# A change to a kernel

A Trainium2 kernel in Tile for eight cores. Each change is traced through the code before it is run; then its result is given, and at the end why.

## The inputs

From the reference program:

~~~python
D_MODEL = 1024
BATCH = 1
SEQ = 512
DEPTH = 2
GRID_W = 64
CTX_LEN = 256
EPS = 1e-6
N_Q_HEADS = 8
N_KV_HEADS = 2
HEAD_DIM = 64
Q_PER_KV = N_Q_HEADS // N_KV_HEADS
ATTN_WIDTH = N_Q_HEADS * HEAD_DIM
KV_WIDTH = N_KV_HEADS * HEAD_DIM
Q_BLOCK = 128
ROPE_THETA = 10000.0
POOL_WINDOWS = (2, 4, 8, 16)
POOL_GROUP = 128
POOL_WIDTH = POOL_GROUP * len(POOL_WINDOWS)
SG_GROUPS = 4
SG_GROUP_WIDTH = 128
SG_CHUNK = 128
SG_WIDTH = SG_GROUPS * SG_GROUP_WIDTH
CONV_WIDTH = 512
CONV_K = 3
EVEN_IN = ATTN_WIDTH + 2 * KV_WIDTH + POOL_WIDTH
ODD_IN = 2 * SG_WIDTH + 3 * CONV_WIDTH
MIX_WIDTH = ATTN_WIDTH + POOL_WIDTH
N_GROUPS = 4
EXPERTS_PER_GROUP = 4
N_EXPERTS = N_GROUPS * EXPERTS_PER_GROUP
TOP_K = 2
D_EXPERT = 256
kernel_name = 'hybrid_diffusion_attn_pool_sgmlp_conv_hmoe'
~~~

The reference program's inputs, by name, type and shape, before any split over the cores:

~~~text
x: bfloat16 [1, 512, 1024]
c: bfloat16 [1, 1024]
ctx: bfloat16 [1, 256, 1024]
c_ctx: bfloat16 [1024]
mod_w: bfloat16 [2, 1024, 6144]
mod_b: bfloat16 [2, 6144]
norm1_g: bfloat16 [2, 1024]
norm2_g: bfloat16 [2, 1024]
even_w_in: bfloat16 [1, 1024, 1280]
q_gain: bfloat16 [1, 64]
k_gain: bfloat16 [1, 64]
pool_w: bfloat16 [1, 4, 128, 128]
pool_scale: bfloat16 [1, 512]
even_w_out: bfloat16 [1, 1024, 1024]
odd_w_in: bfloat16 [1, 1024, 2560]
sg_gain: bfloat16 [1, 4, 128]
sg_w: bfloat16 [1, 4, 128, 128]
sg_b: bfloat16 [1, 4, 128]
conv_w: bfloat16 [1, 3, 1, 512]
odd_w_out: bfloat16 [1, 1024, 1024]
router_g_w: bfloat16 [2, 1024, 4]
router_g_b: bfloat16 [2, 4]
router_e_w: bfloat16 [2, 1024, 16]
router_e_b: bfloat16 [2, 16]
w_gate: bfloat16 [2, 16, 1024, 256]
w_up: bfloat16 [2, 16, 1024, 256]
w_down: bfloat16 [2, 16, 256, 1024]
~~~

## The kernel

This version passes the check below. Parts that the changes do not touch are left out, as marked.

~~~python
import numpy as np
import ml_dtypes
import concourse.bass as bass
from concourse import mybir
from concourse.kernels.custom_comms import mesh
AF = mybir.ActivationFunctionType
ALU = mybir.AluOpType
AX = mybir.AxisListType
BF = mybir.dt.bfloat16
F32 = mybir.dt.float32
G = [list(range(8))]
EPS = 1e-6
LNEXP = "natural_log_exp_and_others"
SILU = "silu_and_others"
def input_shard_spec():
    r = ("core_a", "core_b", "hbm")
    return {
        "ctx": (None, r, None),
        "w_gate": (None, r, None, None),
        "w_up": (None, r, None, None),
        "w_down": (None, r, None, None),
    }
def _consts():
    ident = np.eye(128)
# ... lines 25 to 60 left out
def kernel(tc, ins, outs):
    nc = tc.nc
    V, S, P, T, SY = nc.vector, nc.scalar, nc.gpsimd, nc.tensor, nc.sync
# ... lines 64 to 70 left out
    def sb(name, bufs=1):
        cm = tc.sbuf_pool(name=name, bufs=bufs)
        return cm
    with sb("main") as mp, nc.allow_low_precision("bf16 intermediates"), nc.allow_non_contiguous_dma("small tables"):
        S.preload_act_table_set(LNEXP)
        pid = SY.partition_id()
        pidA = S.partition_id()
        pidV = V.partition_id()
        def tile(shape, dt, name, bufs=None):
            if name[:2] in ("e0", "e1"):
                name = "e" + name[2:]
            return mp.tile(shape, dt, name=name, tag=name, **({} if bufs is None else {"bufs": bufs}))
        ET = mybir.EngineType
        sp_order = tc.manual_schedule(engines={ET.SP, ET.PE, ET.Activation, ET.DVE})
        sp_order.__enter__()
        chain = []
        DEPTH = 5
        RING = 13
        gates = {}
        pending_gate = []
        def gate(name):
            pending_gate.append(name)
        def open_gate(name, inst):
            for i in gates.get(name, ()):
                tc.add_manual_dep(i, inst.ins.name, mybir.DependencyInfo(mybir.DependencyClass.Sync, mybir.DependencyReason.DATA), reason="weights behind an exchange")
        def wload(out_ap, in_ap):
            i = SY.dma_start(out=out_ap, in_=in_ap).ins
            if len(chain) >= DEPTH:
                tc.add_manual_dep(i, chain[-DEPTH].name, mybir.DependencyInfo(mybir.DependencyClass.Sync, mybir.DependencyReason.DATA), reason="bounded DMA queue")
            chain.append(i)
            while pending_gate:
                gates.setdefault(pending_gate.pop(), []).append(i)
        def wload_k(out_t, in_ap, n=2):
            src = in_ap.rearrange("(k p) n -> p k n", p=128)
            for k in range(0, 8, n):
                wload(out_t[:, k : k + n, :], src[:, k : k + n, :])
        def wslot(name, k=8):
            return mp.tile([128, k, 4096 // k], BF, name=name, tag="wring", bufs=RING)
# ... lines 109 to 112 left out
        def bank(tag, shape, dt, name):
            return pspool.tile(shape, dt, name=name, tag=tag)
        def pair(tag, name):
            return pspool.tile([128, 2, 512], F32, name=name, tag=tag)
        def warm(n, cols=256, tag="W"):
            wt = bank(tag, [128, 512], F32, "warm")
            for _ in range(2 * n):
                T.matmul(wt[:, 0:cols], lhsT=wz[:, 0:128], rhs=wz[:, 0:cols], start=True, stop=True)
        warm(7)
        xr = mp.tile([112, 1024], BF, name="xr", tag="e_yr0")
        S.dma_start(out=xr[0:64, :], in_=ins["x"][0, bass.ds(pidA * 64, 64), :])
        S.dma_start(out=xr[64:96, :], in_=ins["ctx"][0])
        S.dma_start(out=xr[96:104, :], in_=ins["x"][0, bass.ds(((pidA + 1) % 8) * 64, 8), :])
        S.dma_start(out=xr[104:112, :], in_=ins["x"][0, bass.ds(((pidA + 7) % 8) * 64 + 56, 8), :])
# ... lines 127 to 129 left out
        P.dma_start(out=vt3a[0:16, :], in_=ins["norm1_g"].rearrange("l (k p) -> (l k) p", p=128))
        P.dma_start(out=vt2[:], in_=ins["mod_b"].rearrange("l (k p) -> (l k) p", p=128))
        for i, nm in ((0, "q_gain"), (1, "k_gain")):
            P.dma_start(out=vt3a[16 + i : 17 + i, :].rearrange("a (h d) -> a h d", h=2), in_=ins[nm][0:1, :].unsqueeze(1).to_broadcast([1, 2, 64]))
        P.dma_start(out=vt3b[0:16, :], in_=ins["norm2_g"].rearrange("l (k p) -> (l k) p", p=128))
        P.dma_start(out=vt3b[16:20, :], in_=ins["pool_scale"].rearrange("l (k p) -> (l k) p", p=128))
        P.dma_start(out=vt3b[20:32, :], in_=ins["conv_w"][0, :, 0, :].rearrange("w (k p) -> (w k) p", p=128))
# ... lines 137 to 141 left out
        ident, bd, rotm, ones_d, emat, ones = (cb[:, 128 * i : 128 * (i + 1)] for i in range(6))
        mwA = mp.tile([128, 8, 256], BF, name="mwA", tag="e_hT")
# ... lines 144 to 153 left out
        wp = wslot("wp")
# ... lines 155 to 159 left out
        mwB = wslot("mwB")
# ... lines 161 to 167 left out
        for hf in range(2):
            wload(wo0a[64 * hf : 64 * hf + 64, :, :], wo[256 * hf : 256 * hf + 256, :].rearrange("(k p) n -> p k n", p=64))
        wo0 = [wo0a[:, i, :] for i in range(4)] + [wo0p[:, i, :] for i in range(4)]
# ... lines 171 to 173 left out
        def load_router(l):
            SY.dma_start(out=rw[:, l, :, 0:4], in_=ins["router_g_w"][l].rearrange("(k p) n -> p k n", p=128))
            SY.dma_start(out=rw[:, l, :, 4:20], in_=ins["router_e_w"][l].rearrange("(k p) n -> p k n", p=128))
            SY.dma_start(out=rb[:, l, 0:4], in_=ins["router_g_b"][l : l + 1, :])
            SY.dma_start(out=rb[:, l, 4:20], in_=ins["router_e_b"][l : l + 1, :])
        load_router(0)
        SY.dma_start(out=sel[:].rearrange("p a b -> p (a b)"), in_=sel_d[bass.ds(pid, 1), :, :].rearrange("a p n -> (a p) n"))
        wg, wu, wd = [], [], []
        def load_moe(l):
            g, u, d = wslot(f"wg{l}", 16), wslot(f"wu{l}", 16), wslot(f"wd{l}", 4)
            def load_down():
                for e in range(2):
                    for m in range(2):
                        wload(d[:, 2 * e + m, :], ins["w_down"][l, e, 128 * m : 128 * m + 128, :])
            for e in range(2):
                if e == 1:
                    if l == 1:
                        load_down()
                    gate(f"t{l}")
                for t_, nm in ((g, "w_gate"), (u, "w_up")):
                    src = ins[nm][l, e].rearrange("(k p) n -> p k n", p=128)
                    for k in (0, 4):
                        wload(t_[:, 8 * e + k : 8 * e + k + 4, :], src[:, k : k + 4, :])
            if l == 0:
                load_down()
            wg.append(g[:].rearrange("p (e k) n -> p e k n", e=2))
            wu.append(u[:].rearrange("p (e k) n -> p e k n", e=2))
            wd.append(d[:].rearrange("p (e m) n -> p e m n", e=2))
        load_moe(0)
        mwL = []
        for hf in range(2):
            t_ = mp.tile([128, 8, 384], BF, name=f"mwL{hf}", tag="wring", bufs=RING)
            wload_k(t_, ins["mod_w"][1, :, bass.ds(pid * 768 + 384 * hf, 384)], 4)
            mwL.append(t_)
        sgw = tile([64, 4, 128], BF, "sgw")
        SY.dma_start(out=sgw[:], in_=ins["sg_w"][0, :, bass.ds((pid % 2) * 64, 64), :].rearrange("g p q -> p g q"))
        sgb = tile([1, 4, 64], BF, "sgb")
        SY.dma_start(out=sgb[:], in_=ins["sg_b"][0:1, :, bass.ds((pid % 2) * 64, 64)])
        sgg = tile([64, 512], BF, "sgg")
        SY.dma_start(out=sgg[:], in_=ins["sg_gain"][0:1].rearrange("a g c -> a (g c)").to_broadcast([64, 512]))
        w1 = ins["odd_w_in"][0]
        wi1 = {}
        for lo in (512, 1024, 2048, 0, 1536):
            wi1[lo] = wslot(f"wi1_{lo}")
            if lo == 0:
                for q in range(4):
                    gate(f"a2a0{q}")
                    wload(wi1[lo][:, 2 * q : 2 * q + 2, :], w1[256 * q : 256 * q + 256, lo : lo + 512].rearrange("(k p) n -> p k n", p=128))
            else:
                wload_k(wi1[lo], w1[:, lo : lo + 512])
        wo1 = []
        for hf in range(2):
            t_ = wslot(f"wo1_{hf}", 4)
            for j in range(4):
                wload(t_[:, j, :], ins["odd_w_out"][0, 512 * hf + 128 * j : 512 * hf + 128 * j + 128, :])
                wo1.append(t_[:, j, :])
        gate("vn")
        load_router(1)
        load_moe(1)
# ... lines 233 to 236 left out
        zr = tile([128, 10, 4, 2], F32, "zr")
# ... lines 238 to 244 left out
        rcv = {"B": tile([128, 8, 4], F32, "rcvB"), "L": tile([128, 8, 6], F32, "rcvL")}
        cc_open = []
        def cc_begin(outs_, n):
            if cc_open:
                cc_open.pop().__exit__(None, None, None)
            cm = tc.collective(replica_groups=G, shared_outs=outs_, sems=n)
            cc = cm.__enter__()
            cc_open.append(cm)
            return cc, list(cc.sems)
        def xch(ccs, out_ap, in_ap, pattern="R P f -> S P R f", a2a=False):
            cc, free = ccs
            sem = free.pop(0)
            kw = {"rearrange" if a2a else "repeat": pattern}
            inc = cc.remote_dma_broadcast_einops(out_ap, in_ap, remote_sem=sem, **kw)
            cc.wait_inc(sem, inc, acquire=[out_ap])
        ccA = cc_begin([mAr[:], kvall[:], rcv["B"][:]], 3)
        def rsqrt(out_ap, in_ap, tmp_ap):
            S.activation(out=tmp_ap, in_=in_ap, func=AF.Ln, bias=epst[0 : in_ap.shape[0], :])
            S.activation(out=out_ap, in_=tmp_ap, func=AF.Exp, scale=-0.5)
        def bt(ap, n=8):
            return ap.unsqueeze(2).to_broadcast([128, n, 64])
        xT = tile([128, 8, 64], F32, "xT")
        mix0 = tile([128, 8, 64], BF, "mix0")
        mod1 = tile([128, 2, 16], F32, "mod1")
        mB = tile([128, 32], F32, "mB")
        mL = tile([128, 48], F32, "mL")
# ... lines 271 to 275 left out
        V.tensor_copy(out=ct[:], in_=pst[:])
        ce = tile([128, 16], F32, "ce")
        S.activation(out=ce[:], in_=ct[:], func=AF.Exp, scale=-1.0)
        V.tensor_scalar_add(out=ce[:], in0=ce[:], scalar1=1.0)
        V.reciprocal(out=ce[:], in_=ce[:])
        sc = tile([128, 16], BF, "sc")
        V.tensor_mul(out=sc[:], in0=ct[:], in1=ce[:])
        scv = sc[:].rearrange("p (v k) -> p k v", v=2)
        xn = mp.tile([112, 1024], BF, name="xn", tag="e_yr1")
        ss = tile([112, 1], F32, "ss")
        S.activation(out=xn[:], in_=xr[:], func=AF.Square, scale=1.0 / 32.0, accum_out=ss[:])
# ... lines 287 to 302 left out
        V.tensor_copy(out=vb[:], in_=psv2[:])
        T.transpose(psv3[:], vt3a[:], ident[0:18, 0:18])
        V.tensor_copy(out=vc[:, 0:16], in_=psv3[:, 0:16])
        V.tensor_copy(out=vc[:, 32:34], in_=psv3[:, 16:18])
# ... lines 307 to 309 left out
        S.copy(out=xT[:], in_=pxr[:])
        V.tensor_scalar_mul(out=xn[:], in0=xr[:], scalar1=rs[:])
        warm(2)
        pxo = bank("d2", [128, 8, 64], BF, "pxo")
        pxc = bank("s2", [128, 4, 32], BF, "pxc")
        pxd = bank("d0", [128, 4, 32], BF, "pxd")
        pxh = bank("W", [128, 8, 16], BF, "pxh")
        for k in range(8):
            T.transpose(pxo[:, k, :], xn[0:64, 128 * k : 128 * k + 128], ident[0:64, 0:64])
        for k in range(8):
            T.transpose((pxc if k < 4 else pxd)[:, k % 4, :], xn[64:96, 128 * k : 128 * k + 128], ident[64:96, 64:96])
        for k in range(8):
            T.transpose(pxh[:, k, :], xn[96:112, 128 * k : 128 * k + 128], ident[96:112, 96:112])
        V.tensor_add(out=mod1[:], in0=mAr[:].rearrange("p r (t v) -> p v (r t)", v=2), in1=vb[:, 0:16].unsqueeze(1).to_broadcast([128, 2, 16]))
        V.scalar_tensor_tensor(out=mod1[:, :, 8:16], in0=mod1[:, :, 8:16], scalar=1.0, in1=vc[:, 0:8].unsqueeze(1).to_broadcast([128, 2, 8]), op0=ALU.add, op1=ALU.mult)
        aO = tile([128, 8, 64], BF, "aO")
        aCs, aCd = tile([128, 4, 32], BF, "aCs"), tile([128, 4, 32], BF, "aCd")
        aC = [(aCs if k < 4 else aCd)[:, k % 4, :] for k in range(8)]
        aH = tile([128, 8, 16], BF, "aH")
        aO32 = mp.tile([128, 8, 64], F32, name="aO32", tag="o_tmp")
        for lo in (0, 4):
            c = slice(lo, lo + 4)
            V.tensor_mul(out=aO32[:, c], in0=pxo[:, c], in1=bt(mod1[:, 0, 8 + lo : 12 + lo], 4))
        for lo, eng in ((0, P), (4, V)):
            c = slice(lo, lo + 4)
            eng.tensor_add(out=aO[:, c], in0=aO32[:, c], in1=bt(mod1[:, 0, lo : lo + 4], 4))
        for k in range(4):
            S.activation(out=aCs[:, k, :], in_=pxc[:, k, :], func=AF.Identity, scale=mod1[:, 1, 8 + k : 9 + k], bias=mod1[:, 1, k : k + 1])
        aC32 = tile([128, 4, 32], F32, "aC32")
        V.tensor_mul(out=aC32[:], in0=pxd[:], in1=mod1[:, 1, 12:16].unsqueeze(2).to_broadcast([128, 4, 32]))
        V.tensor_add(out=aCd[:], in0=aC32[:], in1=mod1[:, 1, 4:8].unsqueeze(2).to_broadcast([128, 4, 32]))
        aH32 = tile([128, 8, 16], F32, "aH32")
        V.tensor_mul(out=aH32[:], in0=pxh[:], in1=mod1[:, 0, 8:16].unsqueeze(2).to_broadcast([128, 8, 16]))
        V.tensor_add(out=aH[:], in0=aH32[:], in1=mod1[:, 0, 0:8].unsqueeze(2).to_broadcast([128, 8, 16]))
        kvT = tile([128, 2, 96], BF, "kvT")
        qT = tile([128, 4, 64], BF, "qT")
        pm = tile([128, 4, 80], F32, "pm")
        cos, sin = rope[:, 0:64], rope[:, 64:128]
        warm(2, tag="d1")
        psk = bank("s2", [128, 96], F32, "psk")
        psvv = bank("d1", [128, 96], F32, "psvv")
        def kvmm(ps, c0, own):
            for k in range(8):
                if own:
                    T.matmul(ps[:, 32:96], lhsT=wkv[:, k, c0 : c0 + 128], rhs=aO[:, k, :], start=k == 0, stop=k == 7, skip_group_check=True)
                else:
                    T.matmul(ps[:, 0:32], lhsT=wkv[:, k, c0 : c0 + 128], rhs=aC[k], start=False, stop=k == 7, skip_group_check=True)
        kvmm(psk, 0, True)
        kvmm(psk, 0, False)
# ... lines 359 to 361 left out
        S.activation(out=k_sq[:], in_=psk[:], func=AF.Square)
        gk = tile([128, 64], BF, "gk")
        V.tensor_scalar_mul(out=gk[:], in0=psk[:, 32:96], scalar1=kg)
# ... lines 365 to 373 left out
        V.scalar_tensor_tensor(out=t1[:], in0=psk[:, 32:96], scalar=kg, in1=cos, op0=ALU.mult, op1=ALU.mult)
        V.tensor_mul(out=t2[:], in0=prk[:, 1, 0:64], in1=sin)
        V.tensor_add(out=t1[:], in0=t1[:], in1=t2[:])
        S.copy(out=kvT[:, 1, :], in_=psvv[:])
        V.scalar_tensor_tensor(out=kvT[:, 0, 0:32], in0=psk[:, 0:32], scalar=kg, in1=k_l1[:, 0:32], op0=ALU.mult, op1=ALU.mult)
# ... lines 379 to 389 left out
        def qmm(hq):
            for j in range(2):
                for k in range(8):
                    for h in range(2):
                        c0 = 256 * h + 64 * (2 * hq + j)
                        T.matmul(psq[hq][64 * h : 64 * h + 64, j, :], lhsT=wq[:, k, c0 : c0 + 64], rhs=aO[:, k, :], start=k == 0, stop=k == 7)
# ... lines 396 to 403 left out
        for hq in range(2):
            prq.append(pair(f"d{1 + hq}", "prq"))
            T.matmul(prq[hq][:, 0, 0:128], lhsT=bd, rhs=fl(q_sq[:, cs[hq]]), start=True, stop=True)
            T.matmul(prq[hq][:, 1, 0:128], lhsT=rotm, rhs=fl(gq[:, cs[hq]]), start=True, stop=True)
            rsqrt(q_l1[:, fs[hq]], prq[hq][:, 0, 0:128], q_l0[:, fs[hq]])
            V.tensor_mul(out=q2[:, cs[hq]], in0=prq[hq][:, 1, 0:128].rearrange("p (a b) -> p a b", a=2), in1=sinb)
            V.tensor_add(out=q1[:, cs[hq]], in0=q1[:, cs[hq]], in1=q2[:, cs[hq]])
        for hq in range(2):
            V.tensor_mul(out=fl(qT[:, cs[hq]]), in0=fl(q1[:, cs[hq]]), in1=q_l1[:, fs[hq]])
        psp = bank("s2", [128, 4, 80], F32, "psp")
        for g in range(4):
            for k in range(8):
                T.matmul(psp[:, g, 0:64], lhsT=wp[:, k, 128 * g : 128 * g + 128], rhs=aO[:, k, :], start=g + k == 0, stop=k == 7, skip_group_check=True)
                T.matmul(psp[:, g, 64:80], lhsT=wp[:, k, 128 * g : 128 * g + 128], rhs=aH[:, k, :], start=False, stop=k == 7, skip_group_check=True)
        mask = ptab[:, 0:80]
        V.tensor_mul(out=pm[:, :, 8:80], in0=psp[:, :, 0:72], in1=mask[:, 8:80].unsqueeze(1).to_broadcast([128, 4, 72]))
        V.tensor_mul(out=pm[:, :, 0:8], in0=psp[:, :, 72:80], in1=mask[:, 0:8].unsqueeze(1).to_broadcast([128, 4, 8]))
        s2 = tile([128, 4, 80], F32, "s2")
        s4 = tile([128, 3, 80], F32, "s4")
        s8 = tile([128, 2, 80], F32, "s8")
        s16 = tile([128, 1, 80], F32, "s16")
        P.tensor_add(out=s2[:, :, 1:79], in0=pm[:, :, 0:78], in1=pm[:, :, 1:79])
        P.tensor_add(out=s4[:, :, 2:78], in0=s2[:, 1:4, 1:77], in1=s2[:, 1:4, 3:79])
        P.tensor_add(out=s8[:, :, 4:76], in0=s4[:, 1:3, 2:74], in1=s4[:, 1:3, 6:78])
        P.tensor_add(out=s16[:, :, 8:72], in0=s8[:, 1:2, 4:68], in1=s8[:, 1:2, 12:76])
# ... lines 429 to 432 left out
        P.tensor_sub(out=db[:], in0=dd[:], in1=pm[:, :, 8:72])
        psv4 = bank("W", [128, 32], BF, "psv4")
        T.transpose(psv4[:], vt3b[:], ident[0:32, 0:32])
        V.tensor_copy(out=vc[:, 16:32], in_=psv4[:, 0:16])
        V.tensor_copy(out=vc[:, 34:50], in_=psv4[:, 16:32])
        nm = tile([128, 2, 128], BF, "nm")
        pT = tile([128, 4, 768], BF, "pT")
        on = tile([128, 2, 2, 64], BF, "on")
# ... lines 441 to 444 left out
        def blk(b):
            half, kv = b // 2, b % 2
            return half, slice(64 * kv, 64 * kv + 64), slice(128 * half, 128 * half + 128)
        def at_S(b):
            half, rows, q_ = blk(b)
            lq = qflat[rows, q_]
            pss = pair(f"d{b % 3}", "pss")
            T.matmul(pss[:, 0, :], lhsT=lq, rhs=kflat[rows, 0:512], start=True, stop=True)
            T.matmul(pss[:, 1, 0:256], lhsT=lq, rhs=kflat[rows, 512:768], start=True, stop=True)
            V.tensor_reduce(out=mxz[:, b, 0:1], in_=fl(pss[:])[:, 0:768], axis=AX.X, op=ALU.max, negate=True)
            stt[b] = pss
        def at_M(b):
            half, rows, q_ = blk(b)
            mx = mxb[rows, 128 * b : 128 * b + 128]
            T.matmul(mx, lhsT=mxz[:, b, :], rhs=ident, start=True, stop=True)
            S.copy(out=nm[rows, half, :], in_=mx)
        def at_T1(b):
            half, rows, q_ = blk(b)
            pT_ = fl(stt[b][:])
            for t in range(6):
                T.matmul(pT_[:, 128 * t : 128 * t + 128], lhsT=kflat[rows, 128 * t : 128 * t + 128], rhs=qflat[rows, q_], start=t % 4 == 0, stop=False, skip_group_check=True)
        def at_T2(b):
            half, rows, q_ = blk(b)
            pT_ = fl(stt[b][:])
            for lo, n in ((0, 4), (512, 2)):
                T.matmul(pT_[:, lo : lo + 128 * n].rearrange("p (n q) -> p n q", n=n), lhsT=emat[rows, :], rhs=nm[rows, half : half + 1, :].to_broadcast([64, n, 128]), start=False, stop=True, skip_group_check=True)
            S.activation(out=pT[:, b, :], in_=pT_[:, 0:768], func=AF.Exp, scale=0.125)
        def at_V(b, po):
            half, rows, q_ = blk(b)
            for t in range(6):
                T.matmul(po[:, half, b % 2, :], lhsT=pT[:, b, 128 * t : 128 * t + 128], rhs=vs[:, t, b % 2, :], start=t == 0, stop=t == 5)
        def at_N(half, po):
            rc = tile([128, 2, 1], F32, f"rc{half}")
            V.reciprocal(out=rc[:], in_=po[:, half, :, 64:65])
            V.tensor_mul(out=on[:, half], in0=po[:, half, :, 0:64], in1=rc[:].to_broadcast([128, 2, 64]))
            pot_ = bank("W", [128, 128], BF, "pot_")
            T.transpose(pot_[:], on[:, half].rearrange("p v d -> p (v d)"), ident)
            V.tensor_copy(out=mix0[:, 2 * half : 2 * half + 2, :], in_=pot_[:].rearrange("p (a b) -> p a b", a=2))
        def mod_piece(w, key, ccs, ps):
            n = len(w)
            for j, (t_, c0_) in enumerate(w):
                for k in range(8):
                    T.matmul(ps[:, j : j + 1], lhsT=t_[:, k, c0_ : c0_ + 128], rhs=sc[:, k : k + 1], start=k == 0, stop=k == 7)
            snd = tile([128, n], F32, "snd" + key)
            V.tensor_copy(out=snd[:], in_=ps)
            xch(ccs, rcv[key][:], snd[:])
        def mod_add(dst, boff, key):
            V.tensor_add(out=dst[:], in0=rcv[key][:].rearrange("p r f -> p (r f)"), in1=vb[:, boff : boff + dst.shape[1]])
        at_S(0)
        psvt = bank("s2", [128, 6, 128], BF, "psvt")
        for t in range(6):
            T.transpose(psvt[:, t, :], vflat[:, 128 * t : 128 * t + 128], ident)
        S.copy(out=vs[:, :, :, 0:64], in_=psvt[:].rearrange("p t (v d) -> p t v d", v=2))
        at_S(1)
        at_S(2)
        po = bank("s2", [128, 2, 2, 65], F32, "po")
        mxb = bank("W", [128, 512], F32, "mxb")
        at_M(0)
        at_T1(0)
        at_M(1)
        at_T2(0)
        at_T1(1)
        at_M(2)
        at_S(3)
        at_T2(1)
        at_T1(2)
        at_V(0, po)
        at_T2(2)
        at_V(1, po)
        at_M(3)
        at_T1(3)
        at_T2(3)
        mod_piece([(mwB, 128 * j) for j in range(4)], "B", ccA, bank("W", [128, 4], F32, "psmoB")[:])
        at_N(0, po)
        at_V(2, po)
        ppl = bank("W", [128, 512], F32, "ppl")
        for g in range(4):
            T.matmul(ppl[:, 64 * g : 64 * g + 64], lhsT=poolw[:, g, :], rhs=db[:, g, :], start=True, stop=True)
        V.tensor_mul(out=mix0[:, 4:8, :], in0=ppl[:, 0:256].rearrange("p (a b) -> p a b", a=4), in1=vc[:, 34:38].unsqueeze(2).to_broadcast([128, 4, 64]))
        def proj_first(w, mix, ms, pss, begin):
            for k in range(8):
                for i, m in enumerate(ms):
                    T.matmul(pss[k // 4][:, k % 4, :], lhsT=w[m][:, 128 * k : 128 * k + 128], rhs=mix[:, m, :], start=begin and k % 4 + i == 0, stop=False, skip_group_check=True)
        def proj_rest(pss, w, mix, ms, h, g, name, nrm):
            tmp = tile([128, 8, 64], F32, "o_tmp")
            hn = tile([128, 8, 64], F32, name)
            for hf in range(2):
                c = slice(4 * hf, 4 * hf + 4)
                for k in range(4 * hf, 4 * hf + 4):
                    for i, m in enumerate(ms):
                        T.matmul(pss[hf][:, k % 4, :], lhsT=w[m][:, 128 * k : 128 * k + 128], rhs=mix[:, m, :], start=False, stop=i == len(ms) - 1, skip_group_check=True)
                V.tensor_mul(out=tmp[:, c], in0=pss[hf][:], in1=bt(g[:, c], 4))
                V.tensor_add(out=hn[:, c], in0=tmp[:, c], in1=h[:, c])
            for hf in range(2):
                nrm.stats(hn, 4 * hf, 4 * hf + 4)
            nrm.scale(hn, 0, 8)
            return hn
        PIECES = ((0, 1), (2, 3), (4, 5), (6,), (7,))
        class Norm:
            def __init__(self, A, B, tag):
                self.A, self.B = A, B
                self.sq = tile([128, 8, 64], BF, "n_sq")
                self.hA = tile([128, 8, 64], F32, "n_hA")
                self.ps = bank(tag, [128, 64], F32, "n_ps")
            def square(self, h, lo, hi):
                S.activation(out=self.sq[:, lo:hi], in_=h[:, lo:hi], func=AF.Square)
            def stats(self, h, lo, hi, square=True):
                if square:
                    self.square(h, lo, hi)
                for k in range(lo, hi):
                    T.matmul(self.ps[:], lhsT=ones_d, rhs=self.sq[:, k, :], start=k == 0, stop=k == 7)
            def scale(self, h, lo, hi):
                V.tensor_mul(out=self.hA[:, lo:hi], in0=h[:, lo:hi], in1=bt(self.A[:, lo:hi], hi - lo))
            def finish(self, sent=None):
                l0 = tile([128, 64], F32, "n_l0")
                l1 = tile([128, 64], F32, "n_l1")
                rsqrt(l1[:], self.ps[:], l0[:])
                t = tile([128, 8, 64], BF, "n_t")
                n = 2 if sent is not None else 4
                for lo in range(0, 8, n):
                    c = slice(lo, lo + n)
                    V.tensor_mul(out=self.hA[:, c], in0=self.hA[:, c], in1=l1[:].unsqueeze(1).to_broadcast([128, n, 64]))
                    self.last = V.tensor_add(out=t[:, c], in0=self.hA[:, c], in1=bt(self.B[:, c], n))
                    if sent is not None:
                        sent(lo // 2, t)
                return t
        def moe_buffers(l):
            tall = tile([128, 4, 8, 2, 64], BF, "e_tall")
            cT = tile([16, 8, 64], BF, "e_cT")
            yr = [tile([128, 8, 2, 64], BF, f"e_yr{q}") for q in range(4)] + [tile([128, 8, 1, 64], BF, "e_yr4")]
            yr[3] = yr[3][:, :, 0:1, :]
            oas = [] if l == 0 else [mp.tile([64, 8, 512], BF, name=f"oa{hf}", tag="wring", bufs=RING) for hf in range(2)]
            ccs = cc_begin([o[:] for o in oas] + [tall[:].rearrange("p a r k t -> p (a r k t)"), cT[:]] + [y[:] for y in yr] + ([rcv["L"][:]] if l == 0 else []), 11 if l == 0 else 15)
            return tall, cT, yr, ccs, oas
        def moe(l, h, nrm, buf, piece, after):
            tall, cT, yr, ccs, oas = buf
            cb2 = tile([128, 2, 512], BF, "e_cb2")
            hT = tile([128, 2, 2, 512], BF, "e_hT")
            t = nrm.finish(lambda q, t_: xch(ccs, tall[:, q].rearrange("p r k t -> p r (k t)"), t_[:, 2 * q : 2 * q + 2, :].rearrange("p k t -> p (k t)")))
            warm(4)
            pl = bank("s2", [64, 20], F32, "pl")
            for k in range(8):
                T.matmul(pl[:], lhsT=t[:, k, :], rhs=rw[:, l, k, :], start=k == 0, stop=False)
            T.matmul(pl[:], lhsT=ones[0:1, 0:64], rhs=rb[:, l, :], start=False, stop=True)
            pgu = {}
            warm(4)
            def gu(e, m, hf):
                if hf == 0:
                    pgu[e, m] = pair(f"d{(2 * e + m) % 3}", "pgu")
                for q in (2 * hf, 2 * hf + 1):
                    for i, w in enumerate((wg, wu)):
                        for k in (2 * q, 2 * q + 1):
                            T.matmul(pgu[e, m][:, i, :], lhsT=w[l][:, e, k, 128 * m : 128 * m + 128], rhs=tall[:, q, :, k % 2, :], start=k == 0, stop=k == 7)
# ... lines 598 to 619 left out
            ee = tile([64, 4], F32, "e_ee")
            S.activation(out=ee[:], in_=ep[:, 0:4], func=AF.Exp, bias=nme[:])
            S.preload_act_table_set(SILU)
            we = tile([64, 4], F32, "e_we")
            ws = tile([64, 1], F32, "e_ws")
            V.scalar_tensor_tensor(out=we[:], in0=ep[:, 0:4], scalar=e8[:, 1:2], in1=ee[:], op0=ALU.is_ge, op1=ALU.mult, accum_out=ws[:])
            V.tensor_mul(out=ws[:], in0=ws[:], in1=gs[:])
            V.reciprocal(out=ws[:], in_=ws[:])
            V.tensor_scalar_mul(out=we[:], in0=we[:], scalar1=ws[:])
            comb = tile([64, 4, 4], BF, "e_comb")
            V.tensor_mul(out=comb[:], in0=goh[:].unsqueeze(2).to_broadcast([64, 4, 4]), in1=we[:].unsqueeze(1).to_broadcast([64, 4, 4]))
            pct = bank("W", [16, 64], BF, "pct")
            T.transpose(pct[:], comb[:].rearrange("p g e -> p (g e)"), ident[0:64, 0:64])
            cTs = tile([16, 64], BF, "e_cTs")
            open_gate(f"t{l}", V.tensor_copy(out=cTs[:], in_=pct[:]))
            xch(ccs, cT[:], cTs[:])
            def bcast(e):
                pcb = bank("s2", [128, 512], F32, "pcb")
                T.matmul(pcb[:], lhsT=sel[:, e, :], rhs=cT[:].rearrange("p r t -> p (r t)"), start=True, stop=True)
                S.copy(out=cb2[:, e, :], in_=pcb[:])
            def act(e, m):
                sg = tile([128, 512], BF, "e_sg", bufs=2)
                S.activation(out=sg[:], in_=pgu[e, m][:, 0, :], func=AF.Silu)
                V.tensor_mul(out=sg[:], in0=sg[:], in1=cb2[:, e, :])
                V.tensor_mul(out=hT[:, e, m, :], in0=pgu[e, m][:, 1, :], in1=sg[:])
            gu(0, 1, 0)
            gu(0, 0, 1)
            bcast(0)
            act(0, 0)
            gu(0, 1, 1)
            act(0, 1)
            gu(1, 0, 0)
            gu(1, 0, 1)
# ... lines 653 to 661 left out
            def down(q, parts):
                if 0 in parts:
                    pyt[q] = pair(f"d{(q + 1) % 3}", "py")
                for i, k in enumerate(PIECES[q]):
                    for p_ in parts:
                        T.matmul(pyt[q][:, i, :], lhsT=wd[l][:, p_ // 2, p_ % 2, 128 * k : 128 * k + 128], rhs=hT[:, p_ // 2, p_ % 2, :], start=p_ == 0, stop=p_ == 3)
            def send(q):
                n = len(PIECES[q])
                ys = tile([128, 8, n, 64], BF, f"e_ys{n}", bufs=2)
                o, i_ = ys[:].rearrange("p s k t -> p k s t"), pyt[q][:, 0:n].rearrange("p k (s t) -> p k s t", s=8)
                yi = S.copy(out=o, in_=i_) if q in (0, 2, 4) else V.tensor_copy(out=o, in_=i_)
                open_gate(f"a2a{l}{q}", yi)
                xch(ccs, yr[q].rearrange("p r k t -> p r (k t)") if q == 3 else yr[q][:].rearrange("p r k t -> p r (k t)"), ys[:].rearrange("p r k t -> p r (k t)"), "R P S F -> S P R F", a2a=True)
            def recv(q):
                n = len(PIECES[q])
                pq = bank("s2", [128, 2, 64], F32, "pq") if q % 2 == 0 else bank("d2", [128, 2, 64], F32, "pq2")
                for r in range(8):
                    T.matmul(pq[:, 0:n].rearrange("p k t -> p (k t)"), lhsT=ident, rhs=yr[q][:, r].rearrange("p k t -> p (k t)"), start=r == 0, stop=r == 7)
                piece(q, pq)
            all_ = (0, 1, 2, 3)
# ... lines 682 to 684 left out
            down(1, all_)
            send(1)
            down(2, all_)
            send(2)
            down(3, all_)
            send(3)
            recv(0)
            down(4, all_)
            send(4)
            recv(1)
            after(0)
            recv(2)
            after(1)
            recv(3)
            after(2)
            recv(4)
            after(3)
            after(4)
        ps = [bank(tg, [128, 4, 64], F32, "o0") for tg in ("d1", "d2")]
        proj_first(wo0, mix0, (0, 1), ps, True)
        at_V(3, po)
        proj_first(wo0, mix0, (4, 5), ps, False)
        at_N(1, po)
        proj_first(wo0, mix0, (6, 7), ps, False)
        mod_add(mB, 16, "B")
        V.scalar_tensor_tensor(out=mB[:, 16:24], in0=mB[:, 16:24], scalar=1.0, in1=vc[:, 16:24], op0=ALU.add, op1=ALU.mult)
        buf = moe_buffers(0)
        nrm = Norm(mB[:, 16:24], mB[:, 8:16], "s2")
        h1 = proj_rest(ps, wo0, mix0, (2, 3), xT, mB[:, 0:8], "h1", nrm)
        h2 = tile([128, 8, 64], F32, "h2")
        nrm2 = []
        def piece0(q, pq):
            if q == 0:
                mod_add(mL, 48, "L")
                for c0, v0 in ((8, 8), (32, 24)):
                    V.scalar_tensor_tensor(out=mL[:, c0 : c0 + 8], in0=mL[:, c0 : c0 + 8], scalar=1.0, in1=vc[:, v0 : v0 + 8], op0=ALU.add, op1=ALU.mult)
                nrm2.append(Norm(mL[:, 8:16], mL[:, 0:8], "W"))
            lo, hi = PIECES[q][0], PIECES[q][-1] + 1
            for i, k in enumerate(PIECES[q]):
                V.scalar_tensor_tensor(out=h2[:, k, :], in0=pq[:, i, :], scalar=mB[:, 24 + k : 25 + k], in1=h1[:, k, :], op0=ALU.mult, op1=ALU.add)
            nrm2[0].square(h2, lo, hi)
            nrm2[0].scale(h2, lo, hi)
        def after0(q):
            nrm2[0].stats(h2, PIECES[q][0], PIECES[q][-1] + 1, False)
        moe(0, h1, nrm, buf, piece0, after0)
        vnr = mp.tile([64, 8, 512], BF, name="vnr", tag="e_tall")
        c2 = cc_begin([vnr[:], zr[:]], 2)
        mix1 = tile([128, 8, 64], BF, "mix1")
        psg = bank("d0", [64, 2, 4, 64], BF, "psg")
        sgT = tile([64, 2, 4, 64], BF, "sgT")
        for s_ in range(2):
            for g in range(4):
                T.transpose(psg[:, s_, g, :], sgw[:, g, 64 * s_ : 64 * s_ + 64], ident[0:64, 0:64])
        a = nrm2[0].finish()
        V.tensor_copy(out=sgT[:], in_=psg[:])
        warm(4)
        pvs = [bank(tg, [64, 256], F32, "pv") for tg in ("s2", "d2")]
        for k in range(8):
            for hf in range(2):
                T.matmul(pvs[hf][:], lhsT=a[:, k, :], rhs=wi1[512][:, k, 256 * hf : 256 * hf + 256], start=k == 0, stop=k == 7)
        def proj4(off, out_ap):
            for j in range(4):
                for k in range(8):
                    T.matmul(out_ap[:, 64 * j : 64 * j + 64], lhsT=wi1[off][:, k, 128 * j : 128 * j + 128], rhs=a[:, k, :], start=k == 0, stop=k == 7)
            return out_ap.rearrange("p (a b) -> p a b", a=4)
        phc, pub = pair("d1", "phc"), pair("d0", "pub")
        phx = proj4(1024, phc[:, 0, 0:256])
        pcg = proj4(2048, phc[:, 1, 0:256])
        pbg = proj4(1536, pub[:, 0, 0:256])
        pu = proj4(0, pub[:, 1, 0:256])
        pss = bank("W", [128, 4, 64], F32, "psS")
        T.matmul(pss[:], lhsT=ones[0:1, :], rhs=sgb[:], start=True, stop=False, skip_group_check=True)
        vsq = tile([64, 512], BF, "vsq")
        vms = tile([64, 4], F32, "vms")
        pvg = mp.tile([64, 512], F32, name="pvg", tag="o_tmp")
        for g in range(4):
            c = slice(128 * g, 128 * g + 128)
            S.activation(out=vsq[:, c], in_=pvs[g // 2][:, 128 * (g % 2) : 128 * (g % 2) + 128], func=AF.Square, scale=128.0 ** -0.5, accum_out=vms[:, g : g + 1])
            if g % 2:
                c = slice(256 * (g // 2), 256 * (g // 2) + 256)
                V.tensor_mul(out=pvg[:, c], in0=pvs[g // 2][:], in1=sgg[:, c])
        vl0 = tile([64, 4], F32, "vl0")
        vl1 = tile([64, 4], F32, "vl1")
        rsqrt(vl1[:], vms[:], vl0[:])
        hx = tile([128, 4, 64], F32, "hx")
        vn = tile([64, 512], BF, "vn")
        for g in range(4):
            c = slice(128 * g, 128 * g + 128)
            if g < 2:
                S.activation(out=vn[:, c], in_=pvg[:, c], func=AF.Copy, scale=vl1[:, g : g + 1])
            else:
                vi = V.tensor_scalar_mul(out=vn[:, c], in0=pvg[:, c], scalar1=vl1[:, g : g + 1])
        open_gate("vn", vi)
        xch(c2, vnr[:], vn[:])
        S.copy(out=hx[:], in_=phx)
        V.tensor_mul(out=z[:, :, 1:65], in0=pcg, in1=hx[:])
        ze = tile([128, 4, 2], F32, "ze")
        V.tensor_copy(out=ze[:, :, 0:1], in_=z[:, :, 1:2])
        V.tensor_copy(out=ze[:, :, 1:2], in_=z[:, :, 64:65])
        xch(c2, zr[:, 1:9].rearrange("p r a b -> p r (a b)"), ze[:].rearrange("p a b -> p (a b)"))
        cw = [vc[:, 38 + 4 * w : 42 + 4 * w] for w in range(3)]
        zc = tile([128, 4, 64], F32, "zc")
        zt = tile([128, 4, 64], F32, "zt")
        V.tensor_mul(out=zc[:], in0=z[:, :, 1:65], in1=bt(cw[1], 4))
        V.tensor_mul(out=zt[:], in0=z[:, :, 0:64], in1=bt(cw[0], 4))
        V.tensor_add(out=zc[:], in0=zc[:], in1=zt[:])
        V.tensor_mul(out=zt[:], in0=z[:, :, 2:66], in1=bt(cw[2], 4))
        V.tensor_add(out=zc[:], in0=zc[:], in1=zt[:])
        u = tile([128, 4, 64], F32, "u")
        S.copy(out=u[:], in_=pu)
        vp = mp.tile([64, 2, 512], BF, name="vp", tag="e_yr3")
        V.tensor_copy(out=vp[:], in_=vnr[:, bass.ds((pidV // 2) * 2, 2), :])
        zh = tile([128, 4, 2], F32, "zh")
        V.tensor_mul(out=zh[:, :, 0:1], in0=zr[:, bass.ds(pidV, 1), :, 1:2].rearrange("p a k b -> p (a k) b"), in1=cw[0].unsqueeze(2))
        V.tensor_mul(out=zh[:, :, 1:2], in0=zr[:, bass.ds(pidV + 2, 1), :, 0:1].rearrange("p a k b -> p (a k) b"), in1=cw[2].unsqueeze(2))
        V.tensor_add(out=zc[:, :, 0:1], in0=zc[:, :, 0:1], in1=zh[:, :, 0:1])
        V.tensor_add(out=zc[:, :, 63:64], in0=zc[:, :, 63:64], in1=zh[:, :, 1:2])
        V.tensor_mul(out=mix1[:, 4:8, :], in0=pbg, in1=zc[:])
        for g in range(4):
            for s_ in range(2):
                T.matmul(pss[:, g, :], lhsT=vp[:, s_, 128 * g : 128 * g + 128], rhs=sgT[:, s_, g, :], start=False, stop=s_ == 1, skip_group_check=True)
        V.tensor_mul(out=mix1[:, 0:4, :], in0=pss[:], in1=u[:])
        ps = [bank(tg, [128, 4, 64], F32, "o1") for tg in ("d1", "d2")]
        proj_first(wo1, mix1, (4, 5, 6, 7), ps, True)
        buf = moe_buffers(1)
        nrm = Norm(mL[:, 32:40], mL[:, 24:32], "s2")
        h3 = proj_rest(ps, wo1, mix1, (0, 1, 2, 3), h2, mL[:, 16:24], "h3", nrm)
        hbs = {}
        def piece1(q, pq):
            hbs[q] = tile([128, 2, 64], BF, "hb", bufs=2)
            for i, k in enumerate(PIECES[q]):
                V.scalar_tensor_tensor(out=hbs[q][:, i, :], in0=pq[:, i, :], scalar=mL[:, 40 + k : 41 + k], in1=h3[:, k, :], op0=ALU.mult, op1=ALU.add)
        def after1(q):
            ccs, oas = buf[3], buf[4]
            n, k0 = len(PIECES[q]), PIECES[q][0]
            pot = bank("W", [64, 2, 128], BF, "pot")
            for i in range(n):
                T.transpose(pot[:, i, :], hbs[q][:, i, :], ident)
            ot = tile([64, 128 * n], BF, f"ot{q}")
            S.copy(out=ot[:], in_=pot[:, 0:n].rearrange("p a b -> p (a b)"))
            oa = oas[k0 // 4][:, :, 128 * (k0 % 4) : 128 * (k0 % 4) + 128 * n]
            xch(ccs, oa, ot[:])
            SY.dma_start(out=out[0].rearrange("(r p) d -> p r d", r=8)[:, :, 128 * k0 : 128 * k0 + 128 * n], in_=oa)
# ... lines 828 to 832 left out
~~~

## The check

Each version is built for the chip and then run in the instruction-level simulator with its race detector on. The run must end, and the outputs must be finite and agree with the reference within bounds. A version can fail by a data race, a semaphore race, a deadlock, NaN or inf, wrong values, a read of memory that it has not written, or a refusal by the build. The simulator fills memory that was never written with NaN and refuses most reads of bytes that still belong to an earlier tile. Tile gives a tile its slot at its first write; tiles of one tag take their slots in the order in which the code first writes them, while other ready work may be reordered; a deadlock over slots is found when the kernel is built.

## Change 1, to the kernel above

~~~diff
--- before.py
+++ after.py
@@ -76,6 +76,7 @@
         pid = SY.partition_id()
         pidA = S.partition_id()
         pidV = V.partition_id()
+        pidP = P.partition_id()
         def tile(shape, dt, name, bufs=None):
             if name[:2] in ("e0", "e1"):
                 name = "e" + name[2:]
@@ -186,13 +187,13 @@
                     for m in range(2):
                         wload(d[:, 2 * e + m, :], ins["w_down"][l, e, 128 * m : 128 * m + 128, :])
             for e in range(2):
-                if e == 1:
-                    if l == 1:
-                        load_down()
-                    gate(f"t{l}")
-                for t_, nm in ((g, "w_gate"), (u, "w_up")):
-                    src = ins[nm][l, e].rearrange("(k p) n -> p k n", p=128)
-                    for k in (0, 4):
+                if e == 1 and l == 1:
+                    load_down()
+                for k in (0, 4):
+                    if e == 1 and k == 4:
+                        gate(f"t{l}")
+                    for t_, nm in ((g, "w_gate"), (u, "w_up")):
+                        src = ins[nm][l, e].rearrange("(k p) n -> p k n", p=128)
                         wload(t_[:, 8 * e + k : 8 * e + k + 4, :], src[:, k : k + 4, :])
             if l == 0:
                 load_down()
@@ -213,14 +214,13 @@
         SY.dma_start(out=sgg[:], in_=ins["sg_gain"][0:1].rearrange("a g c -> a (g c)").to_broadcast([64, 512]))
         w1 = ins["odd_w_in"][0]
         wi1 = {}
+        behind = {(0, 0): 0, (0, 2): 1, (1536, 0): 2, (1536, 2): 3, (1536, 3): 4}
         for lo in (512, 1024, 2048, 0, 1536):
             wi1[lo] = wslot(f"wi1_{lo}")
-            if lo == 0:
-                for q in range(4):
-                    gate(f"a2a0{q}")
-                    wload(wi1[lo][:, 2 * q : 2 * q + 2, :], w1[256 * q : 256 * q + 256, lo : lo + 512].rearrange("(k p) n -> p k n", p=128))
-            else:
-                wload_k(wi1[lo], w1[:, lo : lo + 512])
+            for q in range(4):
+                if (lo, q) in behind:
+                    gate(f"a2a0{behind[lo, q]}")
+                wload(wi1[lo][:, 2 * q : 2 * q + 2, :], w1[256 * q : 256 * q + 256, lo : lo + 512].rearrange("(k p) n -> p k n", p=128))
         wo1 = []
         for hf in range(2):
             t_ = wslot(f"wo1_{hf}", 4)
@@ -322,10 +322,10 @@
             T.transpose(pxh[:, k, :], xn[96:112, 128 * k : 128 * k + 128], ident[96:112, 96:112])
         V.tensor_add(out=mod1[:], in0=mAr[:].rearrange("p r (t v) -> p v (r t)", v=2), in1=vb[:, 0:16].unsqueeze(1).to_broadcast([128, 2, 16]))
         V.scalar_tensor_tensor(out=mod1[:, :, 8:16], in0=mod1[:, :, 8:16], scalar=1.0, in1=vc[:, 0:8].unsqueeze(1).to_broadcast([128, 2, 8]), op0=ALU.add, op1=ALU.mult)
-        aO = tile([128, 8, 64], BF, "aO")
+        aOH = tile([128, 8, 80], BF, "aOH")
+        aO, aH = aOH[:, :, 0:64], aOH[:, :, 64:80]
         aCs, aCd = tile([128, 4, 32], BF, "aCs"), tile([128, 4, 32], BF, "aCd")
         aC = [(aCs if k < 4 else aCd)[:, k % 4, :] for k in range(8)]
-        aH = tile([128, 8, 16], BF, "aH")
         aO32 = mp.tile([128, 8, 64], F32, name="aO32", tag="o_tmp")
         for lo in (0, 4):
             c = slice(lo, lo + 4)
@@ -340,7 +340,7 @@
         V.tensor_add(out=aCd[:], in0=aC32[:], in1=mod1[:, 1, 4:8].unsqueeze(2).to_broadcast([128, 4, 32]))
         aH32 = tile([128, 8, 16], F32, "aH32")
         V.tensor_mul(out=aH32[:], in0=pxh[:], in1=mod1[:, 0, 8:16].unsqueeze(2).to_broadcast([128, 8, 16]))
-        V.tensor_add(out=aH[:], in0=aH32[:], in1=mod1[:, 0, 0:8].unsqueeze(2).to_broadcast([128, 8, 16]))
+        V.tensor_add(out=aH, in0=aH32[:], in1=mod1[:, 0, 0:8].unsqueeze(2).to_broadcast([128, 8, 16]))
         kvT = tile([128, 2, 96], BF, "kvT")
         qT = tile([128, 4, 64], BF, "qT")
         pm = tile([128, 4, 80], F32, "pm")
@@ -413,8 +413,7 @@
         psp = bank("s2", [128, 4, 80], F32, "psp")
         for g in range(4):
             for k in range(8):
-                T.matmul(psp[:, g, 0:64], lhsT=wp[:, k, 128 * g : 128 * g + 128], rhs=aO[:, k, :], start=g + k == 0, stop=k == 7, skip_group_check=True)
-                T.matmul(psp[:, g, 64:80], lhsT=wp[:, k, 128 * g : 128 * g + 128], rhs=aH[:, k, :], start=False, stop=k == 7, skip_group_check=True)
+                T.matmul(psp[:, g, :], lhsT=wp[:, k, 128 * g : 128 * g + 128], rhs=aOH[:, k, :], start=k == 0, stop=k == 7)
         mask = ptab[:, 0:80]
         V.tensor_mul(out=pm[:, :, 8:80], in0=psp[:, :, 0:72], in1=mask[:, 8:80].unsqueeze(1).to_broadcast([128, 4, 72]))
         V.tensor_mul(out=pm[:, :, 0:8], in0=psp[:, :, 72:80], in1=mask[:, 0:8].unsqueeze(1).to_broadcast([128, 4, 8]))
@@ -457,7 +456,7 @@
             half, rows, q_ = blk(b)
             mx = mxb[rows, 128 * b : 128 * b + 128]
             T.matmul(mx, lhsT=mxz[:, b, :], rhs=ident, start=True, stop=True)
-            S.copy(out=nm[rows, half, :], in_=mx)
+            (V.tensor_copy if b == 3 else S.copy)(out=nm[rows, half, :], in_=mx)
         def at_T1(b):
             half, rows, q_ = blk(b)
             pT_ = fl(stt[b][:])
@@ -497,26 +496,27 @@
         S.copy(out=vs[:, :, :, 0:64], in_=psvt[:].rearrange("p t (v d) -> p t v d", v=2))
         at_S(1)
         at_S(2)
-        po = bank("s2", [128, 2, 2, 65], F32, "po")
+        pob = bank("s2", [128, 264], F32, "po")
+        po = pob[:, 0:260].rearrange("p (h v d) -> p h v d", h=2, v=2)
         mxb = bank("W", [128, 512], F32, "mxb")
         at_M(0)
         at_T1(0)
+        at_T2(0)
         at_M(1)
-        at_T2(0)
         at_T1(1)
+        at_T2(1)
         at_M(2)
         at_S(3)
-        at_T2(1)
         at_T1(2)
+        at_T2(2)
         at_V(0, po)
-        at_T2(2)
-        at_V(1, po)
+        mod_piece([(mwB, 128 * j) for j in range(4)], "B", ccA, pob[:, 260:264])
         at_M(3)
         at_T1(3)
         at_T2(3)
-        mod_piece([(mwB, 128 * j) for j in range(4)], "B", ccA, bank("W", [128, 4], F32, "psmoB")[:])
+        at_V(1, po)
+        at_V(2, po)
         at_N(0, po)
-        at_V(2, po)
         ppl = bank("W", [128, 512], F32, "ppl")
         for g in range(4):
             T.matmul(ppl[:, 64 * g : 64 * g + 64], lhsT=poolw[:, g, :], rhs=db[:, g, :], start=True, stop=True)
@@ -536,6 +536,7 @@
                 V.tensor_mul(out=tmp[:, c], in0=pss[hf][:], in1=bt(g[:, c], 4))
                 V.tensor_add(out=hn[:, c], in0=tmp[:, c], in1=h[:, c])
             for hf in range(2):
+                warm(2 - hf)
                 nrm.stats(hn, 4 * hf, 4 * hf + 4)
             nrm.scale(hn, 0, 8)
             return hn
@@ -587,7 +588,6 @@
                 T.matmul(pl[:], lhsT=t[:, k, :], rhs=rw[:, l, k, :], start=k == 0, stop=False)
             T.matmul(pl[:], lhsT=ones[0:1, 0:64], rhs=rb[:, l, :], start=False, stop=True)
             pgu = {}
-            warm(4)
             def gu(e, m, hf):
                 if hf == 0:
                     pgu[e, m] = pair(f"d{(2 * e + m) % 3}", "pgu")
@@ -628,11 +628,6 @@
             V.tensor_scalar_mul(out=we[:], in0=we[:], scalar1=ws[:])
             comb = tile([64, 4, 4], BF, "e_comb")
             V.tensor_mul(out=comb[:], in0=goh[:].unsqueeze(2).to_broadcast([64, 4, 4]), in1=we[:].unsqueeze(1).to_broadcast([64, 4, 4]))
-            pct = bank("W", [16, 64], BF, "pct")
-            T.transpose(pct[:], comb[:].rearrange("p g e -> p (g e)"), ident[0:64, 0:64])
-            cTs = tile([16, 64], BF, "e_cTs")
-            open_gate(f"t{l}", V.tensor_copy(out=cTs[:], in_=pct[:]))
-            xch(ccs, cT[:], cTs[:])
             def bcast(e):
                 pcb = bank("s2", [128, 512], F32, "pcb")
                 T.matmul(pcb[:], lhsT=sel[:, e, :], rhs=cT[:].rearrange("p r t -> p (r t)"), start=True, stop=True)
@@ -643,6 +638,11 @@
                 V.tensor_mul(out=sg[:], in0=sg[:], in1=cb2[:, e, :])
                 V.tensor_mul(out=hT[:, e, m, :], in0=pgu[e, m][:, 1, :], in1=sg[:])
             gu(0, 1, 0)
+            pct = bank("W", [16, 64], BF, "pct")
+            T.transpose(pct[:], comb[:].rearrange("p g e -> p (g e)"), ident[0:64, 0:64])
+            cTs = tile([16, 64], BF, "e_cTs")
+            open_gate(f"t{l}", V.tensor_copy(out=cTs[:], in_=pct[:]))
+            xch(ccs, cT[:], cTs[:])
             gu(0, 0, 1)
             bcast(0)
             act(0, 0)
@@ -688,22 +688,24 @@
             send(2)
             down(3, all_)
             send(3)
-            recv(0)
             down(4, all_)
             send(4)
+            recv(0)
             recv(1)
             after(0)
+            warm(1, tag="d0")
             recv(2)
             after(1)
+            warm(1, tag="d0")
             recv(3)
             after(2)
+            warm(2, tag="d0")
             recv(4)
             after(3)
             after(4)
         ps = [bank(tg, [128, 4, 64], F32, "o0") for tg in ("d1", "d2")]
-        proj_first(wo0, mix0, (0, 1), ps, True)
         at_V(3, po)
-        proj_first(wo0, mix0, (4, 5), ps, False)
+        proj_first(wo0, mix0, (0, 1, 4, 5), ps, True)
         at_N(1, po)
         proj_first(wo0, mix0, (6, 7), ps, False)
         mod_add(mB, 16, "B")
@@ -736,8 +738,8 @@
             for g in range(4):
                 T.transpose(psg[:, s_, g, :], sgw[:, g, 64 * s_ : 64 * s_ + 64], ident[0:64, 0:64])
         a = nrm2[0].finish()
-        V.tensor_copy(out=sgT[:], in_=psg[:])
-        warm(4)
+        S.copy(out=sgT[:], in_=psg[:])
+        warm(3)
         pvs = [bank(tg, [64, 256], F32, "pv") for tg in ("s2", "d2")]
         for k in range(8):
             for hf in range(2):
@@ -759,10 +761,11 @@
         pvg = mp.tile([64, 512], F32, name="pvg", tag="o_tmp")
         for g in range(4):
             c = slice(128 * g, 128 * g + 128)
-            S.activation(out=vsq[:, c], in_=pvs[g // 2][:, 128 * (g % 2) : 128 * (g % 2) + 128], func=AF.Square, scale=128.0 ** -0.5, accum_out=vms[:, g : g + 1])
-            if g % 2:
-                c = slice(256 * (g // 2), 256 * (g // 2) + 256)
-                V.tensor_mul(out=pvg[:, c], in0=pvs[g // 2][:], in1=sgg[:, c])
+            pv_ = pvs[g // 2][:, 128 * (g % 2) : 128 * (g % 2) + 128]
+            S.activation(out=vsq[:, c], in_=pv_, func=AF.Square, scale=128.0 ** -0.5, accum_out=vms[:, g : g + 1])
+        for hf in (0, 1):
+            c = slice(256 * hf, 256 * hf + 256)
+            V.tensor_mul(out=pvg[:, c], in0=pvs[hf][:], in1=sgg[:, c])
         vl0 = tile([64, 4], F32, "vl0")
         vl1 = tile([64, 4], F32, "vl1")
         rsqrt(vl1[:], vms[:], vl0[:])
@@ -773,14 +776,13 @@
             if g < 2:
                 S.activation(out=vn[:, c], in_=pvg[:, c], func=AF.Copy, scale=vl1[:, g : g + 1])
             else:
-                vi = V.tensor_scalar_mul(out=vn[:, c], in0=pvg[:, c], scalar1=vl1[:, g : g + 1])
-        open_gate("vn", vi)
+                V.tensor_scalar_mul(out=vn[:, c], in0=pvg[:, c], scalar1=vl1[:, g : g + 1])
         xch(c2, vnr[:], vn[:])
         S.copy(out=hx[:], in_=phx)
         V.tensor_mul(out=z[:, :, 1:65], in0=pcg, in1=hx[:])
         ze = tile([128, 4, 2], F32, "ze")
         V.tensor_copy(out=ze[:, :, 0:1], in_=z[:, :, 1:2])
-        V.tensor_copy(out=ze[:, :, 1:2], in_=z[:, :, 64:65])
+        open_gate("vn", V.tensor_copy(out=ze[:, :, 1:2], in_=z[:, :, 64:65]))
         xch(c2, zr[:, 1:9].rearrange("p r a b -> p r (a b)"), ze[:].rearrange("p a b -> p (a b)"))
         cw = [vc[:, 38 + 4 * w : 42 + 4 * w] for w in range(3)]
         zc = tile([128, 4, 64], F32, "zc")
@@ -795,20 +797,19 @@
         vp = mp.tile([64, 2, 512], BF, name="vp", tag="e_yr3")
         V.tensor_copy(out=vp[:], in_=vnr[:, bass.ds((pidV // 2) * 2, 2), :])
         zh = tile([128, 4, 2], F32, "zh")
-        V.tensor_mul(out=zh[:, :, 0:1], in0=zr[:, bass.ds(pidV, 1), :, 1:2].rearrange("p a k b -> p (a k) b"), in1=cw[0].unsqueeze(2))
-        V.tensor_mul(out=zh[:, :, 1:2], in0=zr[:, bass.ds(pidV + 2, 1), :, 0:1].rearrange("p a k b -> p (a k) b"), in1=cw[2].unsqueeze(2))
-        V.tensor_add(out=zc[:, :, 0:1], in0=zc[:, :, 0:1], in1=zh[:, :, 0:1])
-        V.tensor_add(out=zc[:, :, 63:64], in0=zc[:, :, 63:64], in1=zh[:, :, 1:2])
-        V.tensor_mul(out=mix1[:, 4:8, :], in0=pbg, in1=zc[:])
+        P.tensor_mul(out=zh[:, :, 0:1], in0=zr[:, bass.ds(pidP, 1), :, 1:2].rearrange("p a k b -> p (a k) b"), in1=cw[0].unsqueeze(2))
+        P.tensor_mul(out=zh[:, :, 1:2], in0=zr[:, bass.ds(pidP + 2, 1), :, 0:1].rearrange("p a k b -> p (a k) b"), in1=cw[2].unsqueeze(2))
+        P.tensor_add(out=zc[:, :, 0:64:63], in0=zc[:, :, 0:64:63], in1=zh[:])
         for g in range(4):
             for s_ in range(2):
                 T.matmul(pss[:, g, :], lhsT=vp[:, s_, 128 * g : 128 * g + 128], rhs=sgT[:, s_, g, :], start=False, stop=s_ == 1, skip_group_check=True)
         V.tensor_mul(out=mix1[:, 0:4, :], in0=pss[:], in1=u[:])
+        V.tensor_mul(out=mix1[:, 4:8, :], in0=pbg, in1=zc[:])
         ps = [bank(tg, [128, 4, 64], F32, "o1") for tg in ("d1", "d2")]
-        proj_first(wo1, mix1, (4, 5, 6, 7), ps, True)
+        proj_first(wo1, mix1, (0, 1, 2, 3), ps, True)
         buf = moe_buffers(1)
         nrm = Norm(mL[:, 32:40], mL[:, 24:32], "s2")
-        h3 = proj_rest(ps, wo1, mix1, (0, 1, 2, 3), h2, mL[:, 16:24], "h3", nrm)
+        h3 = proj_rest(ps, wo1, mix1, (4, 5, 6, 7), h2, mL[:, 16:24], "h3", nrm)
         hbs = {}
         def piece1(q, pq):
             hbs[q] = tile([128, 2, 64], BF, "hb", bufs=2)
~~~

### Trace

**1. Hunks in order.**
- `pidP = P.partition_id()`: a Pool register.
- `load_moe`: gate `t{l}` moves to e=1, k=4; g and u loads interleave.
- `wi1`: all loads are quarters; gates a2a00 to a2a04 sit on `wi1[0]` and `wi1[1536]`.
- `aO`, `aH`: slices of one tile `aOH` [128,8,80]; `psp` takes one 80-column matmul per (g, k).
- `at_M(3)` copies on Vector.
- Attention is reordered; `mod_piece` B writes `pob[:, 260:264]` in the `po` bank (tag s2).
- `warm(2 - hf)` (tag W) enters `proj_rest`; one `warm(4)` goes.
- The `pct`/`cTs`/`cT` exchange moves behind `gu(0, 1, 0)`.
- `recv(0)` moves behind `send(4)`; warms on d0 appear between receives.
- `at_V(3)` precedes the merged `proj_first`.
- `sgT` copies on Scalar; the `pvg` multiplies follow all squares; gate vn opens at the second `ze` copy.
- `zh` and the edge add move to Pool; the mix1 halves swap.

**2. Gate t{l}.** `gate` appends a name, and the next `wload` takes it. At e=1, k=4 that is `t_[:, 12:16]` of g. Ungated before it are g and u rows 0:4, 4:8 and 8:12. Could the Tensor queue now need gated bytes before opening the gate? `gu(0, 1, 0)` precedes the `pct` transpose, and its `k in (2 * q, 2 * q + 1)` with q=0,1 reads e=0, k 0 to 3, which lie in rows 0:8. It also needs `tall` pieces 0 and 1, sent from `nrm.finish` without `cT`. `load_down` for l=0 and `mwL` queue behind the gate, but `comb` needs neither. For l=1 `load_down` stays ahead. The printed path has no cycle. Part of the router code is left out; its printed end, `comb`, is formed before the moved transpose.

**3. Gates a2a0q.** `behind` holds (0,0):0, (0,2):1, (1536,0):2, (1536,2):3 and (1536,3):4. Layer 0 calls `open_gate` for q 0 to 4, so each name has an opener. Does a send need a load queued behind its own gate? `yi` reads `pyt[q]`, from wd, hT and nothing of wi1. `send(4)` now precedes every `recv`, so gate 4 cannot wait on a receive. Quarter q covers rows 256q to 256q+255 and slots 2q, 2q+1, the same two-slot pieces as `wload_k` with n=2.

**4. Gate vn.** It attaches to the first `wload` of `load_moe(1)`, since `load_router` uses `SY.dma_start`. The `ze` copy needs z, hence `phx` and `pcg`, from wi1[1024] and wi1[2048], both queued earlier. The intervening Tensor work needs wi1[0] and wi1[1536], also earlier. Nothing loops back.

**5. aOH.** Bytes per partition: 8·80·2 = 1280, against 1024+256 before. Printed uses are `aO[:, c]`, `aO[:, k, :]` and `out=aH`. Columns 0:64 come from Pool and Vector, 64:80 from Vector, all eight k rows, before `psp` reads them. The rhs is [128,80], the output 80 columns.

**6. psp flags.** Every g now starts with `start=k == 0`. A start clears the bits of the whole bank on the quadrants that the matmul writes (here all of them), as the Trainium skill's PSUM page states, but not data. Group g=0 ends at k=7 before g=1 starts; g=3 likewise follows g=2. No cleared group accumulates again. Four groups take 1280 of 2048 bytes.

**7. pob.** 264·4 = 1056 bytes; columns 0:260 split as 2·2·65. Order on the bank: `at_V(0)` six matmuls, complete; four `mod_piece` columns of eight each; `at_V(1)`, `at_V(2)`, and later `at_V(3)`. Each group opens with start and closes before the next, so bit clearing is harmless. Vector's `snd` copy reads 260:264 while Tensor may approach `at_V(1)`: is that a collision? Tile serializes same-bank accesses of two engines within a tensor, and this is one tensor. Semaphore pops from `ccA` keep their order, since B is still last among the printed exchanges.

**8. Attention order.** `at_T2(0)` reads `nm[rows, half]` after `at_M(0)` writes it. `at_S(3)` reuses d0 after the Exp of `at_T2(0)`, now earlier still. For b=3 Vector runs the `at_S(3)` reduce, then `snd`, then the nm copy; Tensor issues `mod_piece` before `at_M(3)`, so the two queues agree. `mxb` keeps W until that copy; `pot_` of `at_N(0)` takes W afterwards. `at_N(0)` follows both `at_V(0)` and `at_V(1)`.

**9. Projections.** `proj_first` with `(0, 1, 4, 5)` starts only at k=0 and k=4 with i=0; the other columns find cleared bits and overwrite. `mix0[:, 0:2]` comes from `at_N(0)` and 4:8 from ppl, both earlier. In layer 1 the halves are (0..3) then (4..7), together all eight; the stop moves with the list inside `proj_rest`.

**10. Warms.** In `proj_rest`, W was last held by `pot_` (layer 0) or `psS` (layer 1). `psS` is read by the mix1 0:4 multiply, which `proj_first` already needs. The statistics sit in s2. During receives, could a warm hit `nrm2`'s open accumulation in W? Those warms use d0, last held by `pyt[2]` and read at `send(2)`. Next on d0 is `pgu` or `psg`, after them.

**11. Receives.** `down(4)` takes d2 after `pyt[1]` was copied by `send(1)`; `recv(1)` takes d2 after `send(4)`. `recv(0)` uses s2. Nothing in `down(4)` awaits `piece(0)`.

**12. sgT and pvg.** Scalar's copy of `psg` releases d0 before `pub`, and needs only the transposes. Both `pvg` halves still precede the `vn` scaling. Squares and multiplies read the same PSUM banks; Tile orders the pairs.

**13. Pool edge work.** Operands zr, vc, zh and zc are SBUF, so Pool's lack of PSUM access is respected; `pbg` stays on Vector. Offsets: pidP 0 to 7, pidP+2 up to 9, with ten zr entries. `zc[:, :, 0:64:63]` names columns 0 and 63: shape [128,4,2], like zh. zh column 0 uses the left neighbour, column 1 the right, as before. Can Pool read early, since the manual order omits it? The `zr` exchange has `acquire=[out_ap]`, zc and zh are tracked tiles, and the zr send precedes this work in the code. Each Pool core serves its own partitions here. The final mix1 multiply follows the Pool add through zc. The lines filling zr's end entries are left out, and the diff does not touch them.

**14. Weighing.** No fault was found. The riskiest new access is Pool's register-offset read of zr on an engine without manual order; `acquire=[out_ap]` in `xch`, with Tile's tracking, closes it. Next is the shared `pob` bank, closed by sequential complete groups in one tensor. The version is expected to pass.

Verdict before the run: it passes the check (chance of passing: 83 in 100).

### Result

The version passed the check.

## Why change 1 passed

A near version deadlocked:

~~~text
concourse.bass_interp.DeadlockException: Deadlock detected!
Tile pot__761 (needed by I-762, InstMatmult from kernel.py::480) is waiting for a slot of tag 'W' of pool 'ps' (bufs=1); all of that tag's slots are held by ppl_753.
If the tiles on a line above must be live at the same time, raise bufs= for their tag or give some of them another tag.
Core 0, ins I-200, InstDMACopy from kernel.py::98 deadlocked waiting for instruction I-978, InstTensorCopy from kernel.py::644 to complete in instruction I-200
Core 0, ins I-201, InstDMACopy from kernel.py::98 deadlocked waiting for instruction I-200, InstDMACopy from kernel.py::98 to start in instruction I-201
[cut]
~~~

From that version to this one:

~~~diff
--- before.py
+++ after.py
@@ -517,8 +517,8 @@
         at_V(1, po)
         at_V(2, po)
+        at_N(0, po)
         ppl = bank("W", [128, 512], F32, "ppl")
         for g in range(4):
             T.matmul(ppl[:, 64 * g : 64 * g + 64], lhsT=poolw[:, g, :], rhs=db[:, g, :], start=True, stop=True)
-        at_N(0, po)
         V.tensor_mul(out=mix0[:, 4:8, :], in0=ppl[:, 0:256].rearrange("p (a b) -> p a b", a=4), in1=vc[:, 34:38].unsqueeze(2).to_broadcast([128, 4, 64]))
         def proj_first(w, mix, ms, pss, begin):
@@ -694,11 +694,11 @@
             recv(1)
             after(0)
-            warm(1)
+            warm(1, tag="d0")
             recv(2)
             after(1)
-            warm(1)
+            warm(1, tag="d0")
             recv(3)
             after(2)
-            warm(2)
+            warm(2, tag="d0")
             recv(4)
             after(3)
~~~

The tightest place is tag `W`, whose message reads `bufs=1`. `at_N(0, po)` stands before `ppl`: its `pot_` takes `W` once the `mxb` copies are done and is freed by its Vector copy into `mix0`. Only then does `ppl` take the slot, to be freed by the `mix0[:, 4:8, :]` multiply.

The near version put `at_N(0, po)` between the `ppl` matmuls and that multiply. The message says `pot__761` waits for `W`, held by `ppl_753`. The multiply that frees `ppl` stood behind the `pot_` copy on Vector, and the code puts DVE and PE in `tc.manual_schedule`. So the transpose waits for the multiply, the multiply for the copy, and the copy for the transpose. The stuck DMA lines are likely consequences.

The second hunk guards another cycle. In layer 0 the `Norm` made by `nrm2.append(Norm(mL[:, 8:16], mL[:, 0:8], "W"))` takes `W` at its first statistics matmul, in `after(0)`, and holds it until `finish()` after `moe`. An untagged `warm(1)` after `after(0)` would wait on Tensor for that release, ahead of the statistics `finish()` needs. The printed part of the message does not reach this; that fault alone is not run. `tag="d0"` avoids it: `pyt[2]` was there and was copied out by `send(2)`.

On a chip. No chip run of this version is shown, and a pass in the simulator leaves that open.

The trace in hindsight. The forecast was right. Step 10 closed the warm risk through `d0`. Step 8 followed `W` from `mxb` to `pot_` but stopped short of `ppl`, so the order of `at_N(0)` and `ppl` that the near run broke was never traced. One false detail is in step 10: "Next on d0 is `pgu` or `psg`". After layer 0's warms the next holder is `psg`, then `pub`; `pgu` comes only in layer 1, and after layer 1's warms the printed code takes `d0` no more. The closing conclusion stands. Steps 2, 3, 7 and 13 leaned partly on left-out lines: the router code, the call `send(0)` that must open gate `a2a00`, the earlier `ccA` exchanges and the end entries of `zr`. The pass settles in the simulator that these gates and exchanges do not stall.

To carry over. When a manually ordered kernel moves or adds a tile on a one-slot PSUM tag, list that tag's holders in code order and check that each holder's last reader is queued before anything that depends on the next holder.
